# A change to a kernel

A Trainium2 kernel in Tile. Each change is traced through the code before it is run; then its result is given, and at the end why.

## The inputs

From the reference program:

~~~python
D_MODEL = 1024
BATCH = 1
SEQ = 1024
DEPTH = 1
HEAD_DIM = 64
N_HEADS = 4
BRANCH_W = N_HEADS * HEAD_DIM
N_BRANCH = 4
Q_BLOCK = 128
CMP_BLOCK = 32
SEL_BLOCK = 64
SEL_TOPK = 16
NSA_WINDOW = 512
SWA_WINDOW = 128
SWA_KV_HEADS = 2
RET_CHUNK = 128
RMS_EPS = 1e-6
LN_EPS = 1e-5
NEG_INF = -1e30
TINY = 1e-30
FORCED_SCORE = 1e4
IN_WIDTHS = (
    BRANCH_W, 6 * HEAD_DIM, 3 * N_HEADS, BRANCH_W,
    BRANCH_W, SWA_KV_HEADS * HEAD_DIM, SWA_KV_HEADS * HEAD_DIM, BRANCH_W,
    BRANCH_W, BRANCH_W, BRANCH_W, BRANCH_W,
    BRANCH_W, BRANCH_W, BRANCH_W, BRANCH_W,
)
IN_W = sum(IN_WIDTHS)
IN_OFFSETS = tuple(int(v) for v in np.cumsum(IN_WIDTHS)[:-1])
D_MIX = D_MODEL
D_CONF = D_MIX // 4
D_ATT = D_MIX // 4
D_SC = D_MIX // 4
D_POOL = D_MIX - D_CONF - D_ATT - D_SC
N_ATT_HEADS = D_ATT // HEAD_DIM
CONF_KERNEL = 31
SC_KERNEL = 3
POOL_WINDOWS = (2, 4, 8, 16)
N_POOL_GROUPS = len(POOL_WINDOWS)
POOL_GROUP_DIM = D_POOL // N_POOL_GROUPS
D_FF = 4 * D_MODEL
def setup_inputs(seed=0):
    out = dict(first_inputs(seed))
    for name, value in second_inputs(seed + 1).items():
        if name != "x":
            out[name + "_2"] = value
    return out
def setup_inputs(seed=0):
    import zlib
    import numpy as np
    out = dict(_drawn_inputs(seed))
    spreads = {}
    factors = {'b_ada': 3.53,
     'norm_g': 3.641,
     'cmp_pos': 8.0,
     'sink': 200.0,
     'b_forget_2': 8.0,
     'conf_ln_g_2': 3.643,
     'conf_ln_b_2': 21.35,
     'pool_scale_2': 2.775,
     'g_ple_pre_2': 5.764}
    for name, (base, spread) in spreads.items():
        noise = np.random.default_rng([zlib.crc32(name.encode()), seed]).standard_normal(out[name].shape)
        drawn = base * np.exp(spread * noise) if base else spread * noise
        out[name] = jnp.asarray(drawn.astype(out[name].dtype))
    for name, factor in factors.items():
        out[name] = (out[name] * factor).astype(out[name].dtype)
    return out
~~~

## The kernel

This version passes the check below. Parts that the changes do not touch are left out, as marked.

~~~python
from contextlib import ExitStack
import numpy as np
import concourse.bass as bass
import concourse.tile as tile
from concourse import mybir
from concourse._compat import with_exitstack
F32 = mybir.dt.float32
F32R = mybir.dt.float32r
AF = mybir.ActivationFunctionType
ALU = mybir.AluOpType
AX = mybir.AxisListType
PSUM = bass.MemoryType.PSUM
DRAM = bass.MemoryType.DRAM
P = 128
S = 1024
D = 1024
NT = S // P
KC = D // P
NEG = -1e30
# ... lines 20 to 26 stand in the diff
    f = np.float32
    p = np.arange(P)[:, None]
    c = {}
    rel = p + 896 - np.arange(1024)[None, :]
    c["trel"] = np.where(rel >= 0, -rel, NEG)
    rel = p + 512 - np.arange(640)[None, :]
    c["wrel"] = np.where((rel >= 0) & (rel < 512), -rel, NEG)
    rel = p + 128 - np.arange(256)[None, :]
    b = np.where((rel >= 0) & (rel < 128), -rel, NEG)
    c["brel"], c["brel2"] = b[:, :128], b[:, 128:]
    t = (np.arange(NT)[None, :, None] * P + p[:, :, None])
# ... lines 38 to 59 left out
    for names in (_C1, _C2):
        a = np.concatenate([np.asarray(c[n], f) for n, _ in names], axis=1)
        assert a.shape == (P, sum(k for _, k in names))
        out.append(np.ascontiguousarray(a, f))
    return out
@with_exitstack
def hybrid_then_mix_kernel(ctx: ExitStack, tc, I, c1, c2, out, dbg=None, upto=99):
    nc = tc.nc
    ve, ac, po, pe, sy = nc.vector, nc.scalar, nc.gpsimd, nc.tensor, nc.sync
    dbg = dbg or {}
    main = ctx.enter_context(tc.tile_pool(name="main", bufs=1))
    ps = ctx.enter_context(tc.tile_pool(name="ps", bufs=1, space=PSUM))
    dram = ctx.enter_context(tc.tile_pool(name="dram", bufs=1, space=DRAM))
    NBLK, NW = _T["NBLK"], _T["NW"]
    uid = [0, 0]
    cur = [main]
    def nm(s):
        uid[0] += 1
        return f"{s}_{uid[0]}"
    def blk(dt=F32, shape=(P, 1024)):
        return main.tile(list(shape), dt, name=nm("blk"), tag="blk", bufs=NBLK)
    def tmp(tag, n, bufs=2, dt=F32):
        return cur[0].tile([P, n], dt, name=nm(tag), tag=tag, bufs=bufs)
    def small(n, tag="sm", bufs=12):
        return main.tile([P, n], F32, name=nm(tag), tag=f"{tag}{n}", bufs=bufs)
    def bank(tag, bufs):
        return ps.tile([P, 512], F32, name=nm(tag), tag=tag, bufs=bufs)
    def mmb():
        return bank("mm", _T["MM"])
    def stb():
        return bank("s", _T["SB"])
    def trb():
        return bank("t", _T["TB"])
    def obk():
        return bank("o", _T["OB"])
    stream_pos = {}
    class stream:
# ... lines 97 to 99 left out
        def __enter__(self):
            if self.name is None:
# ... lines 102 to 104 left out
        def __exit__(self, *a):
            if self.name is None:
# ... lines 107 to 110 left out
    def pick(key, pattern):
        i = turn.get(key, 0)
        turn[key] = i + 1
        return pattern[i % len(pattern)]
    def copy(dst, src, eng, scale=None):
        if eng == "a":
            return ac.activation(dst, src, AF.Copy, scale=1.0 if scale is None else scale)
        if scale is None:
            return ve.tensor_copy(dst, src)
        return ve.tensor_scalar_mul(dst, src, scale)
    def sub_lo(lo, x, hi, eng="v", scale=1.0):
        if eng == "p":
            po.tensor_tensor(lo, x, hi.bitcast(F32), op=ALU.subtract)
        else:
            ve.scalar_tensor_tensor(out=lo, in0=x, scalar=scale, in1=hi.bitcast(F32), op0=ALU.mult, op1=ALU.subtract)
    def const_tile(src, names, tag):
        n = sum(k for _, k in names)
        t = main.tile([P, n], F32, name=tag, tag=tag, bufs=1)
        sy.dma_start(t[:], src[:, :n])
# ... lines 130 to 134 left out
    class W:
        pass
    def split_w(w, raws, per, n, tag, bufs, hieng, loeng):
        for b, raw in raws:
            hi = main.tile([P, per, n], F32R, name=nm("wh"), tag=tag, bufs=bufs or NW)
            lo = main.tile([P, per, n], F32R, name=nm("wl"), tag=tag, bufs=bufs or NW)
            with stream(_T["STW"], -20000000):
              copy(hi[:], raw[:], pick("whi", hieng or _T["WHI"]))
              sub_lo(lo[:], raw[:], hi[:], pick("wlo", loeng or (_T["WLO2"] if uid[1] else _T["WLO"])))
            w.h[b] = hi
            w.l[b] = lo
    def load_w(srcs, n, kc=KC, per=None, tag="w", bufs=None, hieng=None, loeng=None, dma=None, order=None):
        per = per or min(kc, 1024 // n)
        w = W()
        w.h, w.l, w.per = {}, {}, per
        raws = []
        order = order or range(kc // per)
        for i, b in enumerate(order):
            raw = main.tile([P, per, n], F32, name=nm("wr"), tag=tag, bufs=bufs or NW)
            for src, c0 in srcs:
                (dma or sy).dma_start(raw[:, :, c0:c0 + src.shape[2]], src[:, b * per:(b + 1) * per, :])
            raws.append((b, raw))
            if len(raws) == _T["SG"] or i == len(order) - 1:
                split_w(w, raws, per, n, tag, bufs, hieng, loeng)
                raws = []
        w.hi = lambda k, c0, c1: w.h[k // per][:, k % per, c0:c1]
        w.lo = lambda k, c0, c1: w.l[k // per][:, k % per, c0:c1]
        return w
    def kview(ap):
        return ap.rearrange("(k p) n -> p k n", p=P)
    class A:
        def __init__(self, nk=KC):
            self.nk = nk
            self.h = [[None] * ((nk + 1) // 2) for _ in range(2)]
            self.l = [[None] * ((nk + 1) // 2) for _ in range(2)]
        def alloc(self, half, kp):
            if self.h[half][kp] is not None:
# ... lines 172 to 174 left out
        def hi(self, k, half, c0=0, c1=512):
            return self.h[half][k // 2][:, k % 2, c0:c1]
        def lo(self, k, half, c0=0, c1=512):
            return self.l[half][k // 2][:, k % 2, c0:c1]
    def mm3(dst, items):
        n = len(items)
        for i, (sh, sl, mh, ml) in enumerate(items):
            pe.matmul(dst, sh, mh, start=(i == 0), stop=False)
            pe.matmul(dst, sh, ml, start=False, stop=False)
            last = pe.matmul(dst, sl, mh, start=False, stop=(i == n - 1))
        return last
    pend = []
    def later(n, fn):
        pend.append([n, fn])
    convs = []
    def conv_steps(n):
        for _ in range(n):
            if convs:
                if next(convs[0], "end") == "end":
                    convs.pop(0)
                elif _T["CALT"]:
                    convs.append(convs.pop(0))
    def product_done(last):
        conv_steps(_T["CPP"])
        due = []
        for e in pend:
            e[0] -= 1
            if e[0] <= 0:
                due.append(e)
        for e in due:
            pend.remove(e)
            with tc.issue_after(last.ins):
                e[1]()
    def gemm_T(dst, w, c0, a, half, ks=None):
        return mm3(dst, [(w.hi(k, c0, c0 + P), w.lo(k, c0, c0 + P), a.hi(k, half), a.lo(k, half))
                         for k in (ks or range(a.nk))])
    def gemm_N(dst, a, t, w, c0, c1, ks=None):
        half, o = t // 4, (t % 4) * P
        return mm3(dst, [(a.hi(k, half, o, o + P), a.lo(k, half, o, o + P), w.hi(k, c0, c1), w.lo(k, c0, c1))
                  for k in (ks or range(a.nk))])
    def transpose(dst, src, ident):
        pe.transpose(dst, src, ident)
    def dump(name, ap):
        if name in dbg:
            sy.dma_start(dbg[name], ap)
# ... lines 220 to 223 left out
    vecs = [("c", I["c"], 0, 8), ("b_ada", I["b_ada"], 0, 16), ("norm_g", I["norm_g"], 0, 8),
            ("ln_g", I["conf_ln_g_2"], 0, 2), ("ln_b", I["conf_ln_b_2"], 0, 2), ("pool_scale", I["pool_scale_2"], 0, 2)]
    vrow = blk(F32, (P, P))
    ncol = 0
    for _, ap, o, n in vecs:
# ... lines 229 to 236 left out
    for name, _, _, n in vecs:
        V[name] = cols[:, o:o + n]
        o += n
    def rstd_of(dst, ss, n, eps, m=1):
        ve.tensor_scalar(dst, ss, 1.0 / n, eps, op0=ALU.mult, op1=ALU.add)
        po.tensor_tensor(dst, dst, mhalf[:, :m], op=ALU.pow)
    def sumsq(dst, src, scr):
        ac.activation(scr, src, AF.Square, accum_out=dst)
    def row_bcast(ap, n, tag=None):
        t = blk() if tag is None else main.tile([P, n], F32, name=nm(tag), tag=tag, bufs=1)
# ... lines 247 to 249 left out
    cur[0] = start.enter_context(tc.tile_pool(name="st", bufs=1))
    x = I["x"][0]
    prev = [None]
    def load(dst, src):
        if prev[0] is None:
            d = sy.dma_start(dst, src)
        else:
            with tc.issue_after(prev[0].ins):
                d = sy.dma_start(dst, src)
        prev[0] = d
        return d
    proj_d = [dram.tile([P, 1024], F32, name=f"proj{t}", tag=f"proj{t}", bufs=1) for t in range(NT)]
    wproj, pin, proj_rows = [], {}, {}
    def proj_load(half, dma):
        pin[half] = blk(F32, (P, 4, 256))
        dma(pin[half][:], I["p_2"][0, 0].rearrange("(t p) n -> p t n", p=P)[:, half * 4:half * 4 + 4, :])
        if not wproj:
            class Q:
                dma_start = staticmethod(dma)
            wproj.append(load_w([(kview(I["w_ple_proj_2"][0]), 0)], 1024, kc=2, dma=Q, **(dict(tag="blk", bufs=NBLK) if _T["PWT"] and dma is load else {})))
    def proj(half, early=False):
        if half not in pin:
            proj_load(half, sy.dma_start)
        b = pin[half]
        pT = A(2)
        pT.alloc(half, 0)
        for k in range(2):
# ... lines 277 to 280 left out
            sub_lo(pT.lo(k, half), tp[:], pT.hi(k, half))
        for t in range(4 * half, 4 * half + 4):
            if early:
                proj_rows[t] = blk()
            for n in range(2):
                cs = slice(n * 512, (n + 1) * 512)
                m = mmb()
                gemm_N(m[:], pT, t, wproj[0], n * 512, n * 512 + 512)
                if early:
                    copy(proj_rows[t][:, cs], m[:], pick("pe", _T["PSE"]), 0.5)
                else:
                    o = tmp("acc", 512)
                    copy(o[:], m[:], "a", 0.5)
                    sy.dma_start(proj_d[t][:, cs], o[:])
    w_ada = kview(I["w_ada"][0])
    w_in = kview(I["w_in"][0])
    hT = A()
    xin, xT = [None] * NT, {}
# ... lines 299 to 302 left out
    def x_norm(half):
        for t in range(4 * half, 4 * half + 4):
            xt = xin[t]
# ... lines 306 to 328 left out
        ac.activation(hT.hi(k, half), src, AF.Identity, scale=a_, bias=s_)
        ve.tensor_scalar(dst, src, a_, s_, op0=ALU.mult, op1=ALU.add)
# ... lines 331 to 336 left out
    def wcols(c0, n=256, **kw):
# ... lines 338 to 342 left out
    ve.scalar_tensor_tensor(out=sc[:], in0=sc[:], scalar=1.0, in1=V["c"], op0=ALU.add, op1=ALU.mult)
# ... lines 344 to 348 left out
    def ada(c0, n, new_u, new_w, dma, side=(), new_t=None):
# ... lines 350 to 370 left out
    def ada_cols(c0):
        us = ada(c0, 256, st_tile("adau", 6, [256]), st_tile("wada", _T["WB"], [4, 256]), load, _T["PEA"], st_tile("adat", 2, [256]))
# ... lines 373 to 462 left out
    def z_half(a, w, half, evac, ms=(0, 1)):
        for m in ms:
            b = mmb()
            last = gemm_T(b[:], w, m * P, a, half)
# ... lines 467 to 482 left out
        def hi(self, k, half, c0=0, c1=512):
            return self.h[k][:, half * 512 + c0:half * 512 + c1]
        def lo(self, k, half, c0=0, c1=512):
# ... lines 486 to 505 left out
        for _ in range(n):
# ... lines 507 to 509 left out
    def pre(n=1):
        for b_, g in pre_todo[:n]:
            wm = kview(I["w_merge"][0, b_])
            w = load_w([(wm[:, :, g * 256:(g + 1) * 256], 0)], 256)
            for half in range(2):
                for m in range(2):
                    b = mmb()
                    last = gemm_T(b[:], w, m * P, hT, half)
# ... lines 518 to 520 left out
                    d = dram.tile([P, 512], F32, name=nm("pre"), tag=nm("pre"), bufs=1)
# ... lines 522 to 525 left out
    def branch_d():
        qT, kT = [blk(), blk()], [blk(), blk()]
        for half in range(2):
            if half:
# ... lines 530 to 532 left out
                cur[0] = att1.enter_context(tc.tile_pool(name="att1", bufs=1))
# ... lines 534 to 549 left out
        ve.tensor_scalar(g2, g2, 0.5, 0.5, op0=ALU.mult, op1=ALU.add)
# ... lines 551 to 578 left out
                    (po if _T["QXP"] else ve).tensor_tensor(qx[:, p * P:(p + 1) * P], qT[p][:, cs], C1["xi"][:, p * P:(p + 1) * P], op=ALU.mult)
# ... lines 580 to 650 left out
    def scores(qs, kh, kl, i, lo, diag=None):
        n = i - lo + 1
        for c0 in range(0, n, 4):
# ... lines 654 to 658 left out
            last = diag is not None and c0 + w // P == n
# ... lines 660 to 663 left out
    def pv(dst, Pm, n, lo, v, start=True, stop=True):
        for c0 in range(0, n, 4):
# ... lines 666 to 670 left out
            t3 = tp[:, :w * P].rearrange("p (j q) -> p j q", q=P)
# ... lines 672 to 684 left out
    def softmax_pair(i, lo, qs, kh, kl, bias, slopes, heads, sink=None, weight=None, diag=None, new=None, norm=None):
# ... lines 686 to 719 left out
        def __init__(self, nh, spare=0):
# ... lines 721 to 734 left out
        for c0 in range(0, NT, 4):
# ... lines 736 to 749 left out
    def attend(y, setup, tile_of, works):
# ... lines 751 to 753 left out
        todo = dict(m=fill, g=pre, q=q, z=lambda: y.gate(len(y.h)))
# ... lines 755 to 790 left out
        return attend(y, lambda p: q_pair(908, p), tile_of, _T["FB"])
# ... lines 792 to 820 left out
        for j, src in enumerate((kc2, vc2)):
# ... lines 822 to 827 left out
        ve.scalar_tensor_tensor(out=h2, in0=t[:64, :64], scalar=1.0, in1=hid[0:64, :64], op0=ALU.add, op1=ALU.mult)
# ... lines 829 to 901 left out
        return attend(y, lambda p: q_pair(0, p), tile_of, _T["FA"])
# ... lines 903 to 938 left out
        return attend(y, setup, tile_of, _T["FC"])
# ... lines 940 to 942 left out
    def merge(bi, y, step):
# ... lines 944 to 946 left out
        def group(g):
# ... lines 948 to 952 left out
            for half in range(2):
                for m in range(2):
                    k = 2 * g + m
                    acc = tmp("acc", 512)
# ... lines 957 to 1022 left out
    def to_T(dst, t, xn):
        half, o = t // 4, (t % 4) * P
        if t % 4 == 0:
            for kp in range(4):
                dst.alloc(half, kp)
        for g in range(2):
            tp = trb()
            for q in range(4):
                transpose(tp[:, q * P:(q + 1) * P], xn[:, (4 * g + q) * P:(4 * g + q + 1) * P], ident)
            for kp in (2 * g, 2 * g + 1):
                src = tp[:, (kp - 2 * g) * 256:(kp - 2 * g) * 256 + 256].rearrange("p (k t) -> p k t", k=2)
                copy(dst.h[half][kp][:, :, o:o + P], src, "a")
                sub_lo(dst.l[half][kp][:, :, o:o + P], src, dst.h[half][kp][:, :, o:o + P], "v")
    def ot(n=1024, bufs=3, tag="ot"):
        return cur[0].tile([P, n], F32, name=nm(tag), tag=f"{tag}{n}", bufs=bufs)
    def pre_norm(src, gb, scr):
        ss = small(1)
        sumsq(ss[:], src, scr)
        r = small(1)
        rstd_of(r[:], ss[:], D, 1e-6)
        ve.scalar_tensor_tensor(out=scr, in0=src, scalar=r[:, 0:1], in1=gb, op0=ALU.mult, op1=ALU.mult)
        return scr
    def half_w(w_ap, n, in_blk, order=None):
        return load_w([(w_ap[:, :, n * 512:(n + 1) * 512], 0)], 512, order=order, **(dict(tag="blk", bufs=NBLK) if in_blk else {}))
    def out_phase(a, w, evac0, finish, ks=None, early=()):
        for t in range(NT):
            for n in range(t in early, 2):
                m = mmb()
                last = gemm_N(m[:], a, t, w[n], 0, 512, ks)
# ... lines 1052 to 1055 left out
    xt, xns = {}, {}
    ph = ctx.enter_context(ExitStack())
    cur[0] = ph.enter_context(tc.tile_pool(name="out1", bufs=1))
    ssq = [cur[0].tile([P, 2], F32, name=f"ssq{t}", tag=f"ssq{t}", bufs=1) for t in range(NT)]
    row = {}
# ... lines 1061 to 1077 left out
    def finish_out1(t):
# ... lines 1079 to 1082 left out
        X = row[t]
        ve.scalar_tensor_tensor(out=X[:], in0=X[:], scalar=r[:, 0:1], in1=fg[:], op0=ALU.mult, op1=ALU.mult)
# ... lines 1085 to 1087 left out
        xn = pre_norm(X[:], gp[:], ot(1024, 2, "xn")[:])
# ... lines 1089 to 1127 left out
    def tap(acc, u, l, w, first, c0=0, c1=S):
# ... lines 1129 to 1133 left out
    us, accs = [], [blk(), blk()]
# ... lines 1135 to 1152 left out
    cur[0] = ph.enter_context(tc.tile_pool(name="att2", bufs=1))
    def xb(dt=F32, shape=(P, 1024)):
        return cur[0].tile(list(shape), dt, name=nm("xb"), tag="xb", bufs=2)
    for m in range(2):
        z_half(hT2, first[m], 1, conf_evac[m])
        convs.append(conv(m, 1))
# ... lines 1159 to 1162 left out
    fl = cur[0].tile([P, NT, 4], F32, name="fl", tag="fl", bufs=1)
    tok_group(hT2, load_w([(w_in2[:, :, 1024:1284], 0)], 260, per=2), 256, 4, lambda t, b: vF.put(t, b, 1.0), fl)
    bf = cur[0].tile([P, 4], F32, name="bf", tag="bf", bufs=1)
    ac.dma_start(bf[:], I["b_forget_2"].to_broadcast([P, 4]))
    ve.tensor_tensor(fl[:], fl[:], bf[:].unsqueeze(1).to_broadcast([P, NT, 4]), op=ALU.add)
    f2 = fl[:].rearrange("p t h -> p (t h)")
    fe = cur[0].tile([P, 32], F32, name="fe", tag="fe", bufs=1)
    ve.scalar_tensor_tensor(out=fe[:], in0=f2, scalar=-1.0, in1=f2, op0=ALU.mult, op1=ALU.min)
    ac.activation(fe[:], fe[:], AF.Exp)
    ac.activation(fe[:], fe[:], AF.Ln, bias=1.0)
    ve.scalar_tensor_tensor(out=f2, in0=f2, scalar=0.0, in1=fe[:], op0=ALU.min, op1=ALU.subtract)
    cF, lf, on = [cur[0].tile([4, 1024], F32, name=nm("Pm"), tag="Pm", bufs=_T["PM"]) for _ in range(3)]
    po.memset(on[:], 1.0)
# ... lines 1176 to 1180 left out
    ve.tensor_tensor_scan(out=cF[:], data0=on[:], data1=lf[:], initial=0.0, op0=ALU.mult, op1=ALU.add)
# ... lines 1182 to 1185 left out
    cF_d = dram.tile([4, 1024], F32, name="cF_d", tag="cF_d", bufs=1)
# ... lines 1187 to 1192 left out
    def attention(p):
# ... lines 1194 to 1196 left out
        for i in range(NT):
            with stream(_T["ST2"], -100000):
                o_ = obk()
                Ps = softmax_pair(i, 0, qs, kh, kl, bias, C2["neg1"], [1.0, 1.0], diag=(identR, causR),
                                  norm=_T["NORM2"], new=blk if 8 * p + i >= _T["PB"] else None)
                for hh in range(2):
                    pv(o_[:, hh * 256:(hh + 1) * 256], Ps[hh], i + 1, 0, vF.at(2 * p + hh))
                join(y32[2 + p][:, i * P:(i + 1) * P], o_)
            yield
    def conf_rest():
        wp = W()
        raw = main.tile([P, 2, 256], F32, name=nm("wr"), tag="w", bufs=NW)
        hi, lo = [cur[0].tile([P, 2, 256], F32R, name=nm("wp"), tag="wp", bufs=2) for _ in range(2)]
        sy.dma_start(raw[:], kview(I["w_conf_pw_2"][0]))
        copy(hi[:], raw[:], "a")
        sub_lo(lo[:], raw[:], hi[:], "p")
        wp.hi = lambda k, c0, c1: hi[:, k, c0:c1]
        wp.lo = lambda k, c0, c1: lo[:, k, c0:c1]
        sa = A(2)
        for half in range(2):
            sa.alloc(half, 0)
            vv = blk(F32, (P, 2, 512))
            for q in range(4):
# ... lines 1220 to 1223 left out
                st = cur[0].tile([P, 6], F32, name=nm("cst6"), tag="cst6", bufs=2)
                mv = cur[0].tile([P, 2], F32, name=nm("cmv"), tag="cmv", bufs=2)
# ... lines 1226 to 1229 left out
                po.tensor_tensor(r[:], r[:], mhalf[:, :1], op=ALU.pow)
                xc = tmp("xc", 256)
                ve.tensor_scalar(xc[:], tp[:, :256], mv[:, 0:1], r[:, 0:1], op0=ALU.subtract, op1=ALU.mult)
# ... lines 1233 to 1235 left out
                for m in range(2):
                    ve.tensor_scalar(vv[:, m, q * P:(q + 1) * P], tp[:, m * P:(m + 1) * P], V["ln_g"][:, m:m + 1],
                                     V["ln_b"][:, m:m + 1], op0=ALU.mult, op1=ALU.add)
                yield
            for m in range(2):
                t = tmp("tz", 512)
                ac.activation(t[:], vv[:, m, :], AF.Tanh, scale=0.5)
                ve.scalar_tensor_tensor(out=vv[:, m, :], in0=t[:], scalar=1.0, in1=vv[:, m, :], op0=ALU.add, op1=ALU.mult)
                copy(sa.hi(m, half), vv[:, m, :], "a")
                sub_lo(sa.lo(m, half), vv[:, m, :], sa.hi(m, half), _T["CLO"])
            for m in range(2):
                if half == 0:
                    y32[m] = blk()
                b = mmb()
                gemm_T(b[:], wp, m * P, sa, half)
                copy(y32[m][:, half * 512:(half + 1) * 512], b[:], "a", 0.5)
            yield
    y32 = {}
    def split_mix(k, halves=(0, 1)):
        for half in halves:
# ... lines 1256 to 1258 left out
            sub_lo(mix.lo(k, half), y32[k][:, cs], mix.hi(k, half), "pv"[half])
# ... lines 1260 to 1275 left out
    def pooling():
        bd = cur[0].tile([P, 2, P], F32, name="bd", tag="bd", bufs=1)
        po.memset(bd[:], 0.0)
        for g in range(4):
            r = slice((g % 2) * 64, (g % 2) * 64 + 64)
            ac.dma_start(bd[r, g // 2, r], I["w_pool_2"][0, g])
        gs = [blk(), blk()]
        z_group(hT2, wcols2(2052), lambda b, m, half: copy(gs[m][:, half * 512:(half + 1) * 512], b[:], "a"))
        for m in range(2):
            g = gs[m]
            s0, s1 = g, blk()
            steps = (1, 2) if m == 0 else (1, 2, 4, 8)
            def shift_add(eng, dst, src, l, r=slice(0, P)):
                eng.tensor_tensor(dst[r, l:], src[r, :S - l], src[r, l:], op=ALU.add)
                copy(dst[r, :l], src[r, :l], "v")
            s2 = blk()
            shift_add(po, s1, g, 1)
            if m == 0:
                lo_, hi_ = slice(0, 64), slice(64, 128)
                shift_add(po, s2, s1, 2, hi_)
                ve.tensor_copy(s2[lo_, :], s1[lo_, :])
                fin, fre = s2, s1
            else:
                lo_, hi_ = slice(0, 64), slice(64, 128)
                shift_add(po, s2, s1, 2)
                shift_add(po, s1, s2, 4)
                shift_add(po, s2, s1, 8, hi_)
                ve.tensor_copy(s2[lo_, :], s1[lo_, :])
                fin, fre = s2, s1
            ve.scalar_tensor_tensor(out=fre[:, 16:], in0=fin[:, 16:], scalar=C2["invw"][:, m:m + 1], in1=g[:, 16:],
                                    op0=ALU.mult, op1=ALU.subtract)
            ve.tensor_mul(fre[:, :16], fin[:, :16], C2["icnt"][:, m * 16:(m + 1) * 16])
            ve.tensor_sub(fre[:, :16], fre[:, :16], g[:, :16])
            for half in range(2):
                cs = slice(half * 512, (half + 1) * 512)
                b = mmb()
# ... lines 1312 to 1314 left out
    def second_qk():
        qk1, w, evac = qk_group(1)
        z_group(hT2, w, evac)
        qk.append(qk1)
    gains = []
    def load_gains():
        for name in ("g_mix_post_2", "g_mlp_pre_2"):
            gains.append(row_bcast(I[name].to_broadcast([P, 1024]), 1024))
    def out_early():
        for t in range(NT // 2):
            m = mmb()
            gemm_N(m[:], mix, t, w_half[0], 0, 512, ks_o)
# ... lines 1327 to 1330 left out
            ve.tensor_mul(early[t], m[:], gains[0][:, :512])
            yield
    steps = dict(A=attention(0), B=attention(1), c=conf_rest(), e=out_early())
    works = dict(g=load_gains, s0=lambda: short_conv(0), s1=lambda: short_conv(1), t=lambda: conv_steps(140), q=second_qk, p=pooling)
    for c in steps:
        works[c] = lambda c=c: next(steps[c])
# ... lines 1337 to 1340 left out
    w_o = kview(I["w_out_2"][0])
    w_half, ks_o = [None, None], [2 * b + j for b in _T["KS"] for j in range(2)]
    ssq_all = main.tile([P, 2 * NT], F32, name="ssr", tag="ssr", bufs=1)
    ssq2 = [ssq_all[:, 2 * t:2 * t + 2] for t in range(NT)]
    early = {}
    def out_weights():
        w_half[0] = half_w(w_o, 0, False, _T["KS"])
    works["w"] = out_weights
    for n in _T["WORK"].split():
        for _ in range(int(n[1:]) if n[0] in "ABce" and n[1:] else 1):
            works[n[0] if n[0] in steps else n]()
        conv_steps(_T["CS"] if n[0] in "A" else 0)
    for k in range(8):
        for hf in range(2):
            dump(f"{('conf', 'att', 'sc', 'pool')[k // 2]}_{k % 2}_{hf}", mix.hi(k, hf).bitcast(F32))
# ... lines 1356 to 1359 left out
    hn = A()
# ... lines 1361 to 1363 left out
    cur[0] = ph.enter_context(tc.tile_pool(name="out2", bufs=1))
    ssq = ssq2
    gpost, gpre = gains
    def evac_out2(t, n, m):
        cs = slice(n * 512, (n + 1) * 512)
        if n == 0 or t in early:
            row[t] = ot(1024, 2, "row")
            xt[t] = ot(1024, 2, "xt")
            sy.dma_start(xt[t][:], x2_d[t][:])
        scr = ot(512, 2, "scr")
        sumsq(ssq[t][:, n:n + 1], m[:], scr[:])
        ve.tensor_mul(row[t][:, cs], m[:], gpost[:, cs])
    def finish_out2(t):
# ... lines 1377 to 1380 left out
        X = xt[t]
        for c0, c1, src in [(0, 512, early[t]), (512, 1024, row[t][:, 512:])] if t in early else [(0, 1024, row[t][:])]:
            ve.scalar_tensor_tensor(out=X[:, c0:c1], in0=src, scalar=r[:, 0:1], in1=X[:, c0:c1], op0=ALU.mult, op1=ALU.add)
        sy.dma_start(h2_d[t][:], X[:])
        if "h2" in dbg:
            sy.dma_start(dbg["h2"][t * P:(t + 1) * P, :], X[:])
        xn = pre_norm(X[:], gpre[:], ot(1024, 2, "xn")[:])
        xns[t] = xn
        if t < NT - 2:
            sy.dma_start(xn_d[t][:], xn)
        if t < 4:
            later(3, lambda: to_T(hn, t, xn))
    out_phase(mix, [w_half[0] or half_w(w_o, 0, False, _T["KS"]), half_w(w_o, 1, True, _T["KS"])], evac_out2, finish_out2,
              ks_o, early)
    w_up, w_down = kview(I["w_up_2"][0]), kview(I["w_down_2"][0])
    NG = 16
    mlp_o = {i: [dram.tile([P, 2, 512], F32, name=f"s{i}_{q}", tag=f"s{i}_{q}", bufs=1) for q in range(NG // 2)]
             for i in ("a11", "a12", "a22", "s1", "s2", "s3", "s4")}
    def chunks(hi, lo):
        return lambda k: (hi[k // 2][:, k % 2, :], lo[k // 2][:, k % 2, :])
    def product(dst, w, x, first):
        for k in range(4):
            (wh, wl), (xh, xl) = w(k), x(k)
            pe.matmul(dst, wh, xh, start=first and k == 0, stop=False, skip_group_check=True)
            pe.matmul(dst, wh, xl, start=False, stop=False, skip_group_check=True)
            last = pe.matmul(dst, wl, xh, start=False, stop=k == 3, skip_group_check=True)
        return last
    def t_pair(t):
        o = t * P
        if t + 4 < NT - 2:
            xb = main.tile([P, 1024], F32, name=nm("wr"), tag="w", bufs=NW)
            ac.dma_start(xb[:], xn_d[t + 4][:])
        else:
            xb = xns[t + 4]
        xa = ot(1024, 2, "xt")
        ac.dma_start(xa[:], xn_d[t][:])
        d, e = ot(1024, 2, "row"), ot(1024, 2, "row")
        k1, k2 = slice(0, 512), slice(512, 1024)
        ve.tensor_tensor(d[:, k1], xb[:, k1], xa[:, k1], op=ALU.subtract)
        ve.tensor_tensor(e[:, k1], xb[:, k2], d[:, k1], op=ALU.subtract)
        ve.tensor_tensor(d[:, k2], xb[:, k2], xb[:, k1], op=ALU.subtract)
        ve.tensor_tensor(e[:, k2], xa[:, k2], e[:, k1], op=ALU.subtract)
        for name, src in (("t1", d[:, k1]), ("b22", xb[:, k2]), ("t2", e[:, k1]), ("t3", d[:, k2]), ("t4", e[:, k2])):
            if name not in parts:
                parts[name] = [[blk(F32R, (P, 2, 512)) for _ in range(2)] for _ in range(2)]
            hi, lo = parts[name]
            tp = trb()
            for q in range(4):
                transpose(tp[:, q * P:(q + 1) * P], src[:, q * P:(q + 1) * P], ident)
            for kp in range(2):
# ... lines 1431 to 1436 stand in the diff
            k0 = 4 * (name == "b21")
            return lambda k: (hn.hi(k0 + k, 0), hn.lo(k0 + k, 0))
        return chunks(*parts[name])
    def up_p1(pa, a, wa):
        last = product(a[:], lambda k: wa(k), right("b11"), True)
        copy(pa[:, 0], a[:], "a")
        product_done(last)
    def relu2(x):
        ac.activation(x, x, AF.Square)
    def up_p2(pa, a, wa):
        last = product(a[:], lambda k: wa(4 + k), right("b21"), False)
        ac.activation(pa[:, 1], a[:], AF.Relu)
        relu2(pa[:, 1])
# ... lines 1450 to 1468 stand in the diff
        return
    ph = ctx.enter_context(ExitStack())
# ... lines 1471 to 1543 stand in the diff
        return t
# ... lines 1545 to 1551 stand in the diff
        X = blk()
# ... lines 1553 to 1567 stand in the diff
        ve.tensor_tensor(dst, a, b, op=op)
    def evac_down(stage, i, b, j):
        lo_, hi_ = acc[j], acc[j + 4]
        c11, c12, c21, c22 = lo_[:, n1], lo_[:, n2], hi_[:, n1], hi_[:, n2]
        if stage == 0:
            if i == 0:
                copy(c11, b, "a")
            elif i == 1:
                add(c12, b, c11)
            elif i == 2:
                add(c22, b, c12)
# ... lines 1579 to 1588 left out
        if i == 0:
            run[j] = cur[0].tile([P, 512], F32, name=nm("run"), tag="run", bufs=4)
            copy(run[j][:], b, "a")
            add(c11, b, c11)
        elif i == 1:
            add(run[j][:], b, run[j][:])
            add(c12, run[j][:], c12)
        elif i == 2:
            add(run[j][:], b, run[j][:])
            add(c22, run[j][:], c22)
            add(c21, run[j][:], c21)
        elif i == 3:
            add(c21, b, c21)
        elif i == 4:
            add(c22, b, c22)
            add(c12, b, c12)
        elif i == 5:
# ... lines 1606 to 1627 stand in the diff
                    add(t2[:], b22[:], t1[:], ALU.subtract)
                    add(b12[:], b22[:], b12[:], ALU.subtract)
                    ts["t1", q], ts["t2", q], ts["t3", q] = t1, t2, b12
                elif i == 3:
# ... lines 1632 to 1639 stand in the diff
                sub_lo(sl[:], S_[:], sh[:])
                sub_lo(tl[:], T[:], th[:])
                for c in range(2):
                    first, stop = q == 0 and c == 0, q == 3 and c == 1
                    for j in range(4):
                        ts_ = slice(j * P, (j + 1) * P)
                        d = banks[j][:]
# ... lines 1647 to 1667 stand in the diff
        r = row[t][:, cs]
        e = xt[t][:, cs]
        ac.activation(r, m, AF.Tanh, scale=0.5)
        ve.scalar_tensor_tensor(out=r, in0=r, scalar=1.0, in1=e, op0=ALU.add, op1=ALU.mult)
        sumsq(ssq[t][:, j:j + 1], r, e)
        (po if _T["PLP"][j] == "p" else ve).tensor_tensor(r, r, lpost[:, cs], op=ALU.mult)
    def finish_ple(t):
        n = len(pieces(t))
        s_ = small(1)
        ve.tensor_tensor(s_[:], ssq[t][:, 0:1], ssq[t][:, 1:2], op=ALU.add)
        if n == 3:
            ve.tensor_tensor(s_[:], s_[:], ssq[t][:, 2:3], op=ALU.add)
        r = small(1)
        rstd_of(r[:], s_[:], D, 1e-6)
        for c0 in (0, 512):
            cs = slice(c0, c0 + 512)
# ... lines 1684 to 1697 stand in the diff
        "w_conf_pw_2", "w_sc_2", "w_pool_2", "pool_scale_2", "w_out_2", "g_mix_post_2", "g_mlp_pre_2", "w_up_2",
        "w_down_2", "g_mlp_post_2", "g_ple_pre_2", "w_ple_gate_2", "w_ple_proj_2", "g_ple_post_2"]
def kernel(**inputs):
    import concourse.bacc as _bacc
    from concourse.bass_utils import run_bass_kernel_spmd as _run
    nc = _bacc.Bacc("TRN2", target_bir_lowering=False, num_devices=1)
    arrays, aps = {}, {}
    data = {name: np.ascontiguousarray(inputs[name]) for name in _INS}
    data["const_1"], data["const_2"] = _shape_constants()
    for name, a in data.items():
        arrays[f"in_{name}_dram"] = a
# ... lines 1709 to 1714 left out
~~~

## The check

Each version is built for the chip and then run in the instruction-level simulator with its race detector on. The run must end, and the outputs must be finite and agree with the reference within bounds. A version can fail by a data race, a semaphore race, a deadlock, NaN or inf, wrong values, a read of memory that it has not written, or a refusal by the build. The simulator fills memory that was never written with NaN and refuses most reads of bytes that still belong to an earlier tile. Tile gives a tile its slot at its first write; tiles of one tag take their slots in the order in which the code first writes them, while other ready work may be reordered; a deadlock over slots is found when the kernel is built.

## Change 1, to the kernel above

~~~diff
--- before.py
+++ after.py
@@ -20,7 +20,7 @@
 LOW = -3e38
 SLOPES = [2.0 ** -2, 2.0 ** -4, 2.0 ** -6, 2.0 ** -8]
 QS = 0.125
-_T = dict(STA='s', XN1=0, PWT=1, PO='0x1', PO2={}, PS=2, PSX=0, PSE='a', PB=99, PEA=(0, 1, 4), WB=8, XL=3, CLO='p', STE=None, STW=None, ST1='b', ST2='b', PLP='pvv', WLO2='p', QXP=1, LW='vp', LEAD=4, FD={0: 'g', 1: 'b', 6: 'g'}, FW=(0, 2), AG=0, PREO=(0, 2, 1), PMB=0, PWB=1, PM=3, SG=2, FA={(0, 2): 'g', (0, 3): 'mmm', (0, 7): 'qm', (1, 0): 'gg', (1, 6): 'gz'}, FB={(0, 3): 'm', (0, 7): 'qm', (1, 3): 'm', (1, 5): 'z', (1, 7): 'm'}, FC={(0, 3): 'mm', (0, 7): 'q', (1, 3): 'zm', (1, 6): 'm'}, NORM='v', NORM2='v', CS=8, MM=2, SB=2, TB=3, OB=1, WHI='aaav', WLO='pv', PTH='a', NW=9, NBLK=31, PTB=2, XN=1, AS=(2, 4, 6, 7), CPP=2, CALT=1, WORK='s0 A A A A A A A A s1 q t B c B B c c B p w B 5 6b c c c 4 0a 1a g 6a 7 3a 2 e e c c c B e B c B 1b e 0b 3b', KS=(2, 0, 3, 1))
+_T = dict(STA='s', XN1=0, PWT=1, PO='0x1', PO2={}, PS=2, PSX=0, PSE='a', PB=99, PEA=(0, 1, 4), WB=8, XL=3, CLO='p', STE=None, STW=None, ST1='b', ST2='b', PLP='pvv', WLO2='p', QXP=1, LW='vp', LEAD=8, FD={0: 'g', 1: 'b', 6: 'g'}, FW=(0, 2), AG=0, PREO=(0, 2, 1), PMB=0, PWB=1, PM=3, SG=2, FA={(0, 2): 'g', (0, 3): 'mmm', (0, 7): 'qm', (1, 0): 'gg', (1, 6): 'gz'}, FB={(0, 3): 'm', (0, 7): 'qm', (1, 3): 'm', (1, 5): 'z', (1, 7): 'm'}, FC={(0, 3): 'mm', (0, 7): 'q', (1, 3): 'zm', (1, 6): 'm'}, NORM='v', NORM2='v', CS=8, MM=2, SB=2, TB=3, OB=1, WHI='aaav', WLO='pv', PTH='a', NW=9, NBLK=31, PTB=2, XN=1, AS=(2, 4, 6, 7), CPP=2, CALT=1, WORK='s0 A A A A A A A A s1 q t B c B B c c B p w B 5 6b c c c 4 0a 1a g 6a 7 3a 2 e e c c c B e B c B 1b e 0b 3b', KS=(2, 0, 3, 1))
 _C1 = [("trel", 1024), ("wrel", 640), ("crel", 256), ("brel", 128), ("brel2", 128), ("dm", 512), ("xi", 256), ("zeta", 256)]
 _C2 = [("ident", 128), ("causal", 128), ("nsl", 4), ("isl", 4), ("valid", 1), ("gch", 2), ("invw", 2), ("icnt", 32), ("neg1", 2)]
 def _shape_constants():
@@ -1431,6 +1431,7 @@
                 s3 = tp[:, kp * 256:kp * 256 + 256].rearrange("p (k t) -> p k t", k=2)
                 copy(hi[kp][:, :, o:o + P], s3, "a")
                 sub_lo(lo[kp][:, :, o:o + P], s3, hi[kp][:, :, o:o + P], "v")
+            yield
     parts = {}
     def right(name):
         if name in ("b11", "b21"):
@@ -1450,19 +1451,22 @@
         product_done(last)
     def up_tile():
         return keep.tile([P, 2, 512], F32, name=nm("pa"), tag="pa", bufs=4)
-    lead = []
-    for g in range(_T["LEAD"]):
+    units = (u for t in range(4) for u in t_pair(t))
+    LED = range(NG - _T["LEAD"], NG)
+    p1_d = {g: dram.tile([P, 512], F32, name=f"p1_{g}", tag=f"p1_{g}", bufs=1) for g in LED}
+    for g in LED:
         w = load_w([(w_up[:, :, g * P:(g + 1) * P], 0)], P)
         pa, a = up_tile(), mmb()
         wa = lambda k, w=w: (w.hi(k, 0, P), w.lo(k, 0, P))
         up_p1(pa, a, wa)
-        if g == 0:
-            for t in range(3):
-                t_pair(t)
+        sy.dma_start(p1_d[g][:], pa[:, 0])
+        next(units, None)
         up_p2(pa, a, wa)
-        if g == 1:
-            t_pair(3)
-        lead.append(pa)
+        sy.dma_start(mlp_o["a11"][g // 2][:, g % 2, :], pa[:, 1])
+        for _ in range(2):
+            next(units, None)
+    for _ in units:
+        pass
     assert not pend
     ph.close()
     if upto <= 7:
@@ -1471,73 +1475,136 @@
     cur[0] = ph.enter_context(tc.tile_pool(name="up", bufs=1))
     def wslot(shape, dt=F32R):
         return main.tile([P] + list(shape), dt, name=nm("wh"), tag="w", bufs=NW)
-    def up_group(g):
+    def us_tile():
+        return cur[0].tile([P, 512], F32, name=nm("us"), tag="us", bufs=6)
+    def up_group(g, hook):
         rf = cur[0].tile([P, 8, 256], F32, name=nm("wu"), tag="wu", bufs=2)
         for fh in range(2):
             c0 = fh * 2048 + g * P
             sy.dma_start(rf[:, :, fh * P:(fh + 1) * P], w_up[:, :, c0:c0 + P])
+        hook()
         a11, a12, a21, a22 = rf[:, :4, :P], rf[:, 4:, :P], rf[:, :4, P:], rf[:, 4:, P:]
         f23, f14 = wslot((2, 4, P), F32), wslot((2, 4, P), F32)
         ve.tensor_tensor(f14[:, 0], a21, a22, op=ALU.add)
         ve.tensor_tensor(f23[:, 0], f14[:, 0], a11, op=ALU.subtract)
         ve.tensor_tensor(f23[:, 1], a11, a21, op=ALU.subtract)
         ve.tensor_tensor(f14[:, 1], a12, f23[:, 0], op=ALU.subtract)
-        if g >= len(lead):
+        led = g in LED
+        pa = up_tile()
+        if led:
+            sy.dma_start(pa[:, 0], p1_d[g][:])
+            sy.dma_start(pa[:, 1], mlp_o["a11"][g // 2][:, g % 2, :])
+        else:
             ha, la = wslot((8, P)), wslot((8, P))
             copy(ha[:], rf[:, :, :P], "a")
             sub_lo(la[:], rf[:, :, :P], ha[:])
             wa = lambda k: (ha[:, k], la[:, k])
-            pa, a = up_tile(), mmb()
+            a = mmb()
             up_p1(pa, a, wa)
-        else:
-            pa = lead[g]
         h23, s23 = wslot((2, 4, P)), wslot((2, 4, P))
         copy(h23[:], f23[:], "a")
         sub_lo(s23[:], f23[:], h23[:])
+        h14, s14 = wslot((2, 4, P)), wslot((2, 4, P))
         b, c = stb(), trb()
         ub = blk(F32, (P, 2, 512))
-        last = product(b[:], lambda k: (h23[:, 0, k], s23[:, 0, k]), right("t2"), True)
-        ve.tensor_tensor(ub[:, 0], b[:], pa[:, 0], op=ALU.add)
-        product_done(last)
-        if g >= len(lead):
+        def p6():
+            last = product(b[:], lambda k: (h23[:, 0, k], s23[:, 0, k]), right("t2"), True)
+            ve.tensor_tensor(ub[:, 0], b[:], pa[:, 0], op=ALU.add)
+            product_done(last)
+        def p7():
+            last = product(b[:], lambda k: (h23[:, 1, k], s23[:, 1, k]), right("t3"), False)
+            ve.tensor_tensor(ub[:, 1], b[:], pa[:, 0], op=ALU.add)
+            product_done(last)
+        def p5():
+            copy(h14[:], f14[:], "a")
+            sub_lo(s14[:], f14[:], h14[:])
+            last = product(c[:], lambda k: (h14[:, 0, k], s14[:, 0, k]), right("t1"), True)
+            if led:
+                q5 = us_tile()
+                copy(q5[:], c[:], "a")
+            else:
+                ve.tensor_tensor(ub[:, 1], c[:], ub[:, 1], op=ALU.add)
+            product_done(last)
+            return q5 if led else None
+        def p4():
+            h22 = wslot((2, 4, P))
+            copy(h22[:, 0], a22, "a")
+            sub_lo(h22[:, 1], a22, h22[:, 0])
+            last = product(b[:], lambda k: (h22[:, 0, k], h22[:, 1, k]), right("t4"), False)
+            ve.tensor_tensor(pa[:, 0], b[:], pa[:, 0], op=ALU.add)
+            product_done(last)
+        def p3():
+            last = product(c[:], lambda k: (h14[:, 1, k], s14[:, 1, k]), right("b22"), False)
+            ve.tensor_tensor(ub[:, 0], c[:], ub[:, 0], op=ALU.add)
+            product_done(last)
+        p6()
+        if led:
+            q5 = p5()
+            p7()
+            ve.tensor_tensor(ub[:, 1], q5[:], ub[:, 1], op=ALU.add)
+            p3()
+            p4()
+        else:
             up_p2(pa, a, wa)
-        last = product(b[:], lambda k: (h23[:, 1, k], s23[:, 1, k]), right("t3"), False)
-        ve.tensor_tensor(ub[:, 1], b[:], pa[:, 0], op=ALU.add)
-        product_done(last)
-        h14, s14 = wslot((2, 4, P)), wslot((2, 4, P))
-        copy(h14[:], f14[:], "a")
-        sub_lo(s14[:], f14[:], h14[:])
-        last = product(c[:], lambda k: (h14[:, 0, k], s14[:, 0, k]), right("t1"), True)
-        ve.tensor_tensor(ub[:, 1], c[:], ub[:, 1], op=ALU.add)
-        product_done(last)
-        h22 = wslot((2, 4, P))
-        copy(h22[:, 0], a22, "a")
-        sub_lo(h22[:, 1], a22, h22[:, 0])
-        last = product(b[:], lambda k: (h22[:, 0, k], h22[:, 1, k]), right("t4"), False)
-        ve.tensor_tensor(pa[:, 0], b[:], pa[:, 0], op=ALU.add)
-        product_done(last)
-        last = product(c[:], lambda k: (h14[:, 1, k], s14[:, 1, k]), right("b22"), False)
-        ve.tensor_tensor(ub[:, 0], c[:], ub[:, 0], op=ALU.add)
-        product_done(last)
+            sy.dma_start(mlp_o["a11"][g // 2][:, g % 2, :], pa[:, 1])
+            p7()
+            p5()
+            p4()
+            p3()
         for x_ in (ub[:, 1], pa[:, 0], ub[:, 0]):
             ac.activation(x_, x_, AF.Relu)
             relu2(x_)
-        us = [cur[0].tile([P, 512], F32, name=nm("us"), tag="us", bufs=6) for _ in range(3)]
+        us = [us_tile() for _ in range(3)]
         po.tensor_tensor(us[0][:], ub[:, 0], ub[:, 1], op=ALU.add)
         po.tensor_tensor(us[1][:], us[0][:], pa[:, 1], op=ALU.subtract)
         po.tensor_tensor(us[2][:], pa[:, 0], us[1][:], op=ALU.subtract)
         po.tensor_tensor(ub[:, 0], pa[:, 1], ub[:, 0], op=ALU.subtract)
-        for name, src in (("a11", pa[:, 1]), ("a22", ub[:, 1]), ("s1", us[0][:]), ("s2", us[1][:]), ("a12", pa[:, 0]),
+        for name, src in (("a22", ub[:, 1]), ("s1", us[0][:]), ("s2", us[1][:]), ("a12", pa[:, 0]),
                           ("s4", us[2][:]), ("s3", ub[:, 0])):
             sy.dma_start(mlp_o[name][g // 2][:, g % 2, :], src)
-    for g in range(NG):
-        up_group(g)
+    raws, left = {}, {}
+    def load_raws(stage, fh, nh):
+        for q in range(4):
+            t = blk(F32, (P, 2, 512))
+            k0 = fh * 16 + stage * 8 + 2 * q
+            sy.dma_start(t[:], w_down[:, k0:k0 + 2, nh * 512:(nh + 1) * 512])
+            raws[stage, fh, nh, q] = t
+    def load_left(stage, name, q):
+        if (stage, name, q) not in left:
+            left[stage, name, q] = blk(F32, (P, 2, 512))
+            sy.dma_start(left[stage, name, q][:], mlp_o[name][stage * 4 + q][:])
+        return left.pop((stage, name, q)) if q is not None else None
+    def first_left(name):
+        for q in range(4):
+            t = load_left(0, name, q)
+            left[0, name, q] = t
+    led, rest = list(LED), list(range(LED[0]))
+    seq = []
+    while rest:
+        seq.append(rest.pop(0))
+        if len(led) > 3:
+            seq.append(led.pop(0))
+    seq += led
+    hooks = {led[0]: lambda: load_raws(0, 0, 0), led[1]: lambda: load_raws(0, 0, 1),
+             led[2]: lambda: (first_left("a11"), load_raws(0, 1, 1), first_left("s2"), load_raws(0, 1, 0))}
+    for g in seq:
+        up_group(g, hooks.get(g, lambda: None))
     ph.close()
     mlp.close()
     ph = ctx.enter_context(ExitStack())
     cur[0] = ph.enter_context(tc.tile_pool(name="mlp", bufs=1))
     def ple_weights(n):
-        return half_w(kview(I["w_ple_gate_2"][0]), n, n == 0)
+        src, w = kview(I["w_ple_gate_2"][0])[:, :, n * 512:(n + 1) * 512], W()
+        w.h, w.l = {}, {}
+        for b in range(4):
+            raw = blk(F32, (P, 2, 512))
+            sy.dma_start(raw[:], src[:, 2 * b:2 * b + 2, :])
+            w.h[b], w.l[b] = [blk(F32R, (P, 2, 512)) if n else wslot((2, 512)) for _ in range(2)]
+            copy(w.h[b][:], raw[:], "a")
+            sub_lo(w.l[b][:], raw[:], w.h[b][:])
+        w.hi = lambda k, c0, c1: w.h[k // 2][:, k % 2, c0:c1]
+        w.lo = lambda k, c0, c1: w.l[k // 2][:, k % 2, c0:c1]
+        return w
     def bcast2(ap):
         t = blk()
         ac.dma_start(t[:], ap)
@@ -1545,7 +1612,7 @@
     acc = [ot(1024, 8, "acc") for _ in range(NT)]
     hg = A()
     gains = {}
-    def finish_mlp(t, after):
+    def finish_mlp(t):
         if not gains:
             gains["post"] = bcast2(I["g_mlp_post_2"].to_broadcast([P, 1024]))
             gains["pre"] = bcast2(I["g_ple_pre_2"].to_broadcast([P, 1024]))
@@ -1553,15 +1620,13 @@
         sy.dma_start(X[:], h2_d[t][:])
         ss = small(1)
         sumsq(ss[:], acc[t][:], ot(1024, 1, "scr")[:])
-        w = blk()
-        po.tensor_tensor(w[:], acc[t][:], gains["post"][:], op=ALU.mult)
         r = small(1)
         rstd_of(r[:], ss[:], D, 1e-6)
-        ve.scalar_tensor_tensor(out=acc[t][:], in0=w[:], scalar=r[:, 0:1], in1=X[:], op0=ALU.mult, op1=ALU.add)
+        ve.scalar_tensor_tensor(out=acc[t][:], in0=acc[t][:], scalar=r[:, 0:1], in1=gains["post"][:], op0=ALU.mult, op1=ALU.mult)
+        ve.tensor_tensor(acc[t][:], acc[t][:], X[:], op=ALU.add)
         if "h3" in dbg:
             sy.dma_start(dbg["h3"][t * P:(t + 1) * P, :], acc[t][:])
-        xn = pre_norm(acc[t][:], gains["pre"][:], X[:])
-        later(after, lambda: to_T(hg, t, xn))
+        return pre_norm(acc[t][:], gains["pre"][:], X[:])
     n1, n2 = slice(0, 512), slice(512, 1024)
     order = (("a11", "b11"), ("s2", "t2"), ("s3", "t3"), ("a22", "t4"), ("s1", "t1"), ("s4", "b22"), ("a12", "b21"))
     def add(dst, a, b, op=ALU.add):
@@ -1606,22 +1671,17 @@
             add(c12, b, c12)
         else:
             add(c11, b, c11)
-    run = {}
-    w_ple = [None, None]
+    run, xn4 = {}, {}
     for stage in range(2):
-        raws, ts = {}, {}
-        for fh, nh in ((0, 0), (0, 1), (1, 1), (1, 0)):
-            for q in range(4):
-                r = blk(F32, (P, 2, 512))
-                k0 = fh * 16 + stage * 8 + 2 * q
-                sy.dma_start(r[:], w_down[:, k0:k0 + 2, nh * 512:(nh + 1) * 512])
-                raws[fh, nh, q] = r
+        ts = {}
         for i, (sn, tn) in enumerate(order):
-            if stage == 1 and i == 5:
-                w_ple[0] = ple_weights(0)
+            if stage == 0 and i >= 3:
+                load_raws(1, *((0, 0), (0, 1), (1, 1), (1, 0))[i - 3])
+            if stage == 1 and i == 6:
+                w_ple = [None, ple_weights(1)]
             banks = [mmb(), mmb(), stb(), stb()] if i % 2 == 0 else [trb(), trb(), trb(), obk()]
             for q in range(4):
-                b11, b12, b22, b21 = (raws[k + (q,)] for k in ((0, 0), (0, 1), (1, 1), (1, 0)))
+                b11, b12, b22, b21 = (raws[(stage,) + k + (q,)] for k in ((0, 0), (0, 1), (1, 1), (1, 0)))
                 if i == 1:
                     t1, t2 = blk(F32, (P, 2, 512)), blk(F32, (P, 2, 512))
                     add(t1[:], b12[:], b11[:], ALU.subtract)
@@ -1632,8 +1692,7 @@
                     add(ts["t2", q][:], b21[:], ts["t2", q][:], ALU.subtract)
                     ts["t4", q] = ts["t2", q]
                 T = {"b11": b11, "b22": b22, "b21": b21}.get(tn) or ts[tn, q]
-                S_ = blk(F32, (P, 2, 512))
-                sy.dma_start(S_[:], mlp_o[sn][stage * 4 + q][:])
+                S_ = load_left(stage, sn, q)
                 sh, sl, th, tl = (wslot((2, 512)) for _ in range(4))
                 copy(sh[:], S_[:], "a")
                 copy(th[:], T[:], "a")
@@ -1647,21 +1706,26 @@
                         pe.matmul(d, sh[:, c, ts_], th[:, c, :], start=first, stop=False)
                         pe.matmul(d, sh[:, c, ts_], tl[:, c, :], start=False, stop=False)
                         last = pe.matmul(d, sl[:, c, ts_], th[:, c, :], start=False, stop=stop)
+                if xn4 and i == 6:
+                    to_T(hg, 4 + q, xn4[4 + q])
             for j in range(4):
                 evac_down(stage, i, banks[j][:], j)
             product_done(last)
             if stage == 1 and i == 4:
                 for t in range(4, 8):
-                    finish_mlp(t, 1)
+                    xn4[t] = finish_mlp(t)
+    w_ple[0] = ple_weights(0)
     for t in range(4):
-        finish_mlp(t, 2 + t)
+        xn = finish_mlp(t)
+        later(4 + 2 * t, lambda t=t, xn=xn: to_T(hg, t, xn))
     lpost = bcast2(I["g_ple_post_2"].to_broadcast([P, 1024]))
     ssq = [cur[0].tile([P, 3], F32, name=f"sst{t}", tag=f"sst{t}", bufs=1) for t in range(NT)]
     last_t = 3
+    row, xt = {}, {}
     pieces = lambda t: [(0, 512), (512, 768), (768, 1024)] if t == last_t else [(0, 512), (512, 1024)]
     def evac_ple(t, j, c0, c1, m):
         cs = slice(c0, c1)
-        if j == 0:
+        if t not in row:
             row[t] = blk()
             xt[t] = blk()
             sy.dma_start(xt[t][:], proj_d[t][:])
@@ -1684,14 +1748,18 @@
             rw = row[t][:, cs]
             ve.scalar_tensor_tensor(out=rw, in0=rw, scalar=r[:, 0:1], in1=acc[t][:, cs], op0=ALU.mult, op1=ALU.add)
             sy.dma_start(out[t * P:(t + 1) * P, cs], rw)
-    w_ple[1] = ple_weights(1)
-    for t in (4, 5, 6, 7, 0, 1, 2, 3):
-        for j, (c0, c1) in enumerate(pieces(t)):
-            m = mmb()
-            last = gemm_N(m[:, :c1 - c0], hg, t, w_ple[c0 // 512], c0 % 512, c0 % 512 + c1 - c0)
-            evac_ple(t, j, c0, c1, m[:, :c1 - c0])
-            product_done(last)
-        finish_ple(t)
+    todo = [(4, 1), (5, 1), (4, 0), (5, 0), (6, 1), (6, 0), (7, 1), (7, 0)]
+    todo += [(t, j) for t in range(4) for j in range(len(pieces(t)))]
+    open_ = {t: len(pieces(t)) for t in range(NT)}
+    for t, j in todo:
+        c0, c1 = pieces(t)[j]
+        m = mmb()
+        last = gemm_N(m[:, :c1 - c0], hg, t, w_ple[c0 // 512], c0 % 512, c0 % 512 + c1 - c0)
+        evac_ple(t, j, c0, c1, m[:, :c1 - c0])
+        product_done(last)
+        open_[t] -= 1
+        if not open_[t]:
+            finish_ple(t)
     ph.close()
 _INS = ["x", "c", "w_ada", "b_ada", "norm_g", "w_in", "cmp_pos", "cmp_w1", "cmp_w2", "sink", "w_merge", "w_br", "w_out",
         "final_g", "p_2", "g_mix_pre_2", "w_in_2", "b_forget_2", "w_conf_dw_2", "conf_ln_g_2", "conf_ln_b_2",
~~~

### Trace

1. The diff, hunk by hunk.
- `_T`: LEAD goes from 4 to 8.
- `t_pair`: becomes a generator, with one `yield` per part name.
- Lead loop: runs over `LED = range(8, 16)`, and sends p1 to `p1_d` and relu² p2 to `mlp_o["a11"]` in DRAM. Tags touched include `w`, `pa`, `t`, `blk`.
- `up_group(g, hook)`: the hook runs after the `rf` loads. Led groups reload `pa` from DRAM and use the order p6, p5, p7, p3, p4 with `q5` from tag `us`. Banks `b` (tag s) and `c` (tag t).
- `load_raws`, `load_left`, `first_left`, `seq`, `hooks`: new early loads into `blk`.
- `ple_weights`: hi/lo now in `w` for n=0 and in `blk` for n=1.
- `finish_mlp`: no `w` tile; returns xn. 
- Stage loop: prefetched raws, `load_left`, and `to_T(hg, ...)` inside i=6 of stage 1.
- Ple loop: new (t, j) order, fresh `row` and `xt`.

2. Does the generator run fully, and before any part is read? The `yield` stands inside the name loop after the kp loop, so each t gives 5 units, 20 in all. Each lead trip takes 1 + 2 = 3. Eight trips would take 24, so the units run out in trip 7, and `for _ in units` sweeps any rest. Parts are first read in `up_group`, after that. `parts = {}` is assigned before the first `next`. Complete.

3. Can suspended units starve tag `w` (9 slots)? `xb` exists there only for t = 0 and 1. Beside it, one trip's raw, hi and lo are live: 4 of 9. `d` and `e` fill the two `row` slots, and the next t's pair follows the last read of these in code order. `pa` has 4 slots, and each lead `pa` ends with its two DMAs. No starvation there.

4. Are the DRAM reloads written first? `p1_d[g]` is written for every g in 8..15, and a led group reads that same key. `mlp_o["a11"][g // 2][:, g % 2, :]` is written in the lead for g = 8..15 and in the `else` arm for 0..7. The final store list drops `a11`, so there is one writer per slice. The source `pa[:, 1]` holds relu² output at the store in both arms. These reads have writers.

5. Do the reordered products still accumulate correctly? On `b`: p6 opens with first=True, then p7, then p4, as before. On `c`: p5 opens, then p3. For a led group `q5` copies `c` before p3 adds to it, and `ub[:, 1]` = q5 + (b + pa) follows p7. p3 now precedes p4, on different banks. `pa[:, 0]` is first overwritten by p4, after both earlier reads. Values agree with the old order.

6. Run `seq` by hand. rest = 0..7, led = 8..15, and a led group is appended only while `len(led) > 3`. The result is 0, 8, 1, 9, 2, 10, 3, 11, 4, 12, 5, 6, 7, then 13, 14, 15. At the end led = [13, 14, 15], so the hooks sit on 13, 14 and 15. The `s2` and `a11` loads for stage 0 cover tiles 0..3, that is groups 0..7, all earlier than 15. The data dependency is sound.

7. Do the hooks fit `blk`, with `NBLK=31`? The five parts take 2 × 2 = 4 tiles each: t1, b22, t2, t3, t4, 20 slots. Each is read again in group 15. `hn` is last read by p2 of group 7; its allocation lines are left out, so it is credited as holding no slot from 13 on.
- Group 13: `load_raws(0, 0, 0)` writes 4, total 24, then `ub` makes 25.
- Group 14: 4 more raws, 28, then `ub` makes 29.
- Group 15: with earlier `ub` tiles gone, 28 are held and 3 are free. The hook writes 4 (`a11`) + 4 (raws 0,1,1) + 4 (`s2`) + 4 (raws 0,1,0) = 16 tiles. Only after them in the code comes the first write of this group's `ub`, in p6: `ve.tensor_tensor(ub[:, 0], b[:], pa[:, 0], op=ALU.add)`.
So 17 first writes in tag order must find slots, and 3 are free.

8. Which slots can come free before that `ub` write? The p6 matmuls need only `h23`, `s23` and `t2`, so they can finish and free 4. p5 reads `t1` and evacuates into `q5`, tag `us`, with no need of `ub`: another 4. That makes 11.
p7 writes bank `b`, which the blocked add must first read, so p7 cannot run and `t3` stays. p4 is on the same bank after p7, so `t4` stays.
p3 uses bank `c` and could be reordered ahead, freeing the 4 of `b22`: 15. That is still below 17.

9. Could the first down product release raws or left tiles instead? For stage 0, i=0, each `S_` of `a11` ends when `sh` and `sl` exist. These use tag `w`, where group 15 still holds `h23`, `s23` and `h22` even if p3 has run. Six slots remain. q=0 takes four and frees one `a11` tile: 16. For q=1, `sh` and `th` take the last two, and `sl` has no slot, so its `S_` stays.
Freeing q=0's four needs matmuls into all four banks. The fourth is the second `stb()`, while tag s has 2 banks and group 15's `b` holds one until p4. The raws stay longer: `b11` is read again at i=1 by `add(t1[:], b12[:], b11[:], ALU.subtract)`. The most generous order, ignoring even the pool closings between, gives 16 slots for 17 first writes.

10. The cycle is thus: `ub` of group 15 waits for hook tiles ahead of it in tag `blk`; those wait for `t3`, `t4` or later readers; p7 and p4 wait for the add that writes `ub`. The load order in the hook lambda is fixed, since the tuple is evaluated at the call.

11. Remaining places, briefly. For `row` and `xt` reset before the ple loop, `if t not in row` writes before `finish_ple`. In todo, t=4 to 7 do j=1 first, and `row[t]` is made on that first visit; both ssq columns are filled before `open_[t]` reaches 0. `to_T(hg, 4 + q, ...)` at i=6 uses tag t while that product's banks are mm and s, and q=0 gives t%4 == 0, so the half is allocated first. The two-step `finish_mlp` is the same algebra.

12. Weighing: data, accumulation and DRAM order check out. The slot count in step 7 does not: 17 ordered first writes in `blk` against at most 16 slots obtainable. It is met while slots are assigned, before anything is simulated, and under every order considered. The forecast is a slot deadlock found in the build; the residual doubt lies in how strictly the tag order binds and in the narrow margin of the most permissive order.

Verdict before the run: it deadlocks (chance of passing: 14 in 100).

### Result

The version deadlocked.

~~~text
DeadlockException: Deadlock detected!
Tile s_3265_17429 (needed by I-17447, InstMatmult from kernel.py::1706) is waiting for a slot of tag 's' of pool 'ps' (bufs=2); all of that tag's slots are held by s_3246_17319, s_3264_17428.
Tile wh_3271_17463 (needed by I-17468, InstTensorScalarPtr from kernel.py::125) is waiting for a slot of tag 'w' of pool 'main' (bufs=9); all of that tag's slots are held by wh_3242_17313, wh_3243_17314, wh_3250_17378, wh_3266_17430, wh_3267_17431, wh_3268_17432, wh_3269_17433, wh_3270_17462, wh_3272_17464.
Tile blk_3248_17321 (needed by I-17334, InstTensorTensor from kernel.py::1512) is waiting for a slot of tag 'blk' of pool 'main' (bufs=31); all of that tag's slots are held by blk_2893_14913, blk_2894_14914, blk_2895_14915, blk_2896_14916, blk_2898_14941, blk_2899_14942, blk_2900_14943, blk_2901_14944, blk_3183_17032, blk_3184_17034, blk_3185_17036, blk_3186_17038, blk_3203_17152, blk_3204_17154, blk_3205_17156, blk_3206_17158, blk_3224_17274, blk_3225_17276, blk_3226_17278, blk_3227_17280, blk_3228_17282, blk_3229_17284, blk_3230_17286, blk_3231_17288, blk_3232_17290, blk_3233_17292, blk_3234 [cut]
If the tiles on a line above must be live at the same time, raise bufs= for their tag or give some of them another tag.
  line 1779, in kernel: with tile.TileContext(nc, schedule_with_timeline_sim=True) as tc:
~~~

## Trying a fix

Steps 7 to 10 find this fault. `blk_3248` is group 15's `ub`, first written at line 1512 behind the hook's sixteen tiles; the cut `blk` line fits their arithmetic. The waits of `s_3265` and `wh_3271` follow from it. `ub` must be first written ahead of `hook()`.

~~~diff
--- before.py
+++ after.py
@@ -1483,5 +1483,4 @@
             c0 = fh * 2048 + g * P
             sy.dma_start(rf[:, :, fh * P:(fh + 1) * P], w_up[:, :, c0:c0 + P])
-        hook()
         a11, a12, a21, a22 = rf[:, :4, :P], rf[:, 4:, :P], rf[:, :4, P:], rf[:, 4:, P:]
         f23, f14 = wslot((2, 4, P), F32), wslot((2, 4, P), F32)
@@ -1539,4 +1538,5 @@
             product_done(last)
         p6()
+        hook()
         if led:
             q5 = p5()
~~~

Before group 15's `ub` stand twenty part tiles, eight raws and perhaps group 14's `ub`: 29 of 31. No later step of the group needs another `blk` slot, so the parts drain and the sixteen hook tiles follow, 24 held. Stage 0 then peaks near 28. The residual risk is the end of the kernel, where the left-out `alloc` likely takes `blk` slots for `hg` and the count comes close to 31. Chance of passing: 81 in 100.

The patched version passed the check.

The run confirms that the patched version builds, ends and agrees with the reference; it was not run on a chip. The patch cures the fault for the check. It gives up the hook's head start over the operand sums and p6 in groups 13, 14 and 15, though 13 and 14 had room. "`ub` must be first written ahead of `hook()`" is too strong: by the count of step 8, putting it ahead of the last quartet would do, since 13 first writes then face 15 slots. That variant was not run. The forecast's remark on `alloc` is a guess at left-out lines.

## Why change 1 failed

The rule comes from the check's text: a tile gets its slot at its first write, and tiles of one tag are first written in code order. If the tag cannot drain further until a tile has been written, the first writes ahead of that tile plus its own must not outnumber the slots that can be found without it. In the code before the change every `w_down` raw and left tile was first written after the group loop, so `ub` had no prefetch tile ahead of it.

On a chip. The build stops while the instructions are being ordered, so no program exists and nothing reaches a chip.

The trace in hindsight. Steps 7 to 9 hold and decided it. The message shows the end state of step 9, with the down product's tiles already holding slots and `ub` still without one. It settles the doubt over tag order and over how far later work may be pulled ahead. Step 7 credited `hn` with no slot on left-out lines; the visible names agree, though the list is cut. The build stopped before it could test step 11's remarks on the later phase; the patched version keeps that code and passed.

To carry over. When prefetch loads of a shared tag are placed before the first write of a tile, and that write must come before the products that free the tag, count the prefetch tiles plus that tile against the free slots and those that can be released without it.
